# A change to a kernel

A Trainium2 kernel in Tile. Each change is traced through the code before it is run; then its result is given, and at the end why.

## The inputs

From the reference program:

~~~python
D_MODEL = 1024
BATCH = 1
SEQ = 256
DEPTH = 1
GRID_W = 64
CTX_LEN = 256
ATTN_WIDTH = 512
N_HEADS = 8
N_KV_HEADS = 2
HEAD_DIM = ATTN_WIDTH // N_HEADS
KV_REP = N_HEADS // N_KV_HEADS
KV_WIDTH = N_KV_HEADS * HEAD_DIM
CONV_WIDTH = D_MODEL - ATTN_WIDTH
CONV_HEADS = 8
CONV_K = 3
MIX_WIDTH = ATTN_WIDTH + CONV_WIDTH
IN_COLS = ATTN_WIDTH + 2 * KV_WIDTH + 3 * CONV_WIDTH
ROPE_THETA = 10000.0
ROPE_AXIS_DIM = HEAD_DIM // 2
ROPE_FREQS = ROPE_AXIS_DIM // 2
Q_BLOCK = 128
N_GROUPS = 4
EXPERTS_PER_GROUP = 8
N_EXPERTS = N_GROUPS * EXPERTS_PER_GROUP
TOP_K = 2
D_EXPERT = 768
MOE_BLOCK = 128
N_MOD = 6
EPS = 1e-6
N_META = 16
CHUNK = 128
PAD = CHUNK - N_META
RET_HEADS = 4
RET_DK = D_MODEL // RET_HEADS
RET_DV = 2 * RET_DK
SB_HEADS = D_MODEL // 64
SB_DH = 64
D_FF = -(-8 * D_MODEL // (3 * 256)) * 256
ROPE_BASE = 10000.0
NORM_EPS = 1e-6
GN_EPS = 1e-5
PROJ_WIDTH = sum(PROJ_SPLIT)
_drawn_inputs = setup_inputs
def setup_inputs(seed=0):
    out = dict(first_inputs(seed))
    for name, value in second_inputs(seed + 1).items():
        if name != "x":
            out[name + "_2"] = value
    return out
def setup_inputs(seed=0):
    import zlib
    import numpy as np
    out = dict(_drawn_inputs(seed))
    spreads = {}
    factors = {'norm1_g': 3.33,
     'q_norm_g': 8.0,
     'k_norm_g': 6.264,
     'attn_out_g': 4.248,
     'conv_out_g': 7.474,
     'norm2_g': 3.214,
     'norm_mix_post_2': 3.342,
     'norm_ffn_pre_2': 3.456,
     'norm_ffn_post_2': 4.617}
    for name, (base, spread) in spreads.items():
        noise = np.random.default_rng([zlib.crc32(name.encode()), seed]).standard_normal(out[name].shape)
        drawn = base * np.exp(spread * noise) if base else spread * noise
        out[name] = __import__('jax').numpy.asarray(drawn.astype(out[name].dtype))
    for name, factor in factors.items():
        out[name] = (out[name] * factor).astype(out[name].dtype)
    return out
~~~

## The kernel

This version passes the check below. Parts that the changes do not touch are left out, as marked.

~~~python
import math
from contextlib import ExitStack
import numpy as np
import concourse.bass as bass
import concourse.tile as tile
from concourse import mybir
from concourse._compat import with_exitstack
F32 = mybir.dt.float32
F32R = mybir.dt.float32r
BF = mybir.dt.bfloat16
AF = mybir.ActivationFunctionType
ALU = mybir.AluOpType
AX = mybir.AxisListType
PSUM = bass.MemoryType.PSUM
D = 1024
NE = 32
DE = 768
CAP = 32
EPS = 1e-6
GN_EPS = 1e-5
PIECE = 1024
RN = 3072
RB = 6
RB2 = 6
def weave(dense, steps, at=None):
    def cost(f):
        return getattr(f, "cost", 1.0)
    if at is None:
        sd, ss = sum(map(cost, dense)), sum(map(cost, steps))
        at, i, cd, cs = [], 0, cost(dense[0]), 0.0
        for st in steps:
            while i < len(dense) - 1 and cd / sd <= cs / ss:
                i += 1
                cd += cost(dense[i])
            at.append(i)
            cs += cost(st)
    j = 0
    while j < len(steps) and at[j] < 0:
        steps[j]()
        j += 1
    for i, d in enumerate(dense):
        d()
        while j < len(steps) and at[j] <= i:
            steps[j]()
            j += 1
    for st in steps[j:]:
        st()
def costs(c, f):
    f.cost = c
    return f
PK = {
# ... lines 52 to 58 stand in the diff
@with_exitstack
def block_pair_kernel(ctx: ExitStack, tc: tile.TileContext, A, out, dbg=None, stop=None):
    nc = tc.nc
    V, S, T, SP = nc.vector, nc.scalar, nc.tensor, nc.sync
    dbg = dbg or {}
    def dump(name, ap):
        if name in dbg:
            SP.dma_start(dbg[name], ap)
    const = ctx.enter_context(tc.tile_pool(name="const", bufs=1))
    mid_stack = ctx.enter_context(ExitStack())
    raw = ctx.enter_context(tc.tile_pool(name="raw", bufs=RB))
    hlp = [None, PIECE]
    PO = nc.gpsimd
    cnt = [0]
    def nm(s):
        cnt[0] += 1
        return f"{s}_{cnt[0]}"
    extra = {"pool": None, "n": 0}
    def raw_tile():
        pool = raw
        if extra["pool"]:
            pool = extra["pool"] if extra["n"] % (RB + RB2) >= RB else raw
            extra["n"] += 1
        return pool.tile([128, RN], F32, tag="raw", name=nm("raw"))
    def load_raw(src, n=RN):
        t = raw_tile()
        SP.dma_start(t[:, :n], src)
        return t[:, :n]
    def kview(ap, k):
        return ap.rearrange("p (k n) -> p k n", k=k)
    def split_w(ap, shape):
        n = int(np.prod(shape))
        h = hlp[0].tile([128, hlp[1]], F32R, tag="wh", name=nm("wh"))
# ... lines 92 to 95 left out
        S.activation(hv, ap, AF.Copy)
        V.tensor_sub(lv, ap, hv)
        return hv, lv
    def pk_load(name, pool, eng):
        n = sum(int(np.prod(sh)) for _, sh in PK[name])
        t = pool.tile([128, n], F32, tag=name, name=name, bufs=1)
        eng.dma_start(t, A[name])
        parts, o = {}, 0
        for p, sh in PK[name]:
            n = int(np.prod(sh))
            parts[p] = t[:, o:o + n] if len(sh) == 1 else kview(t[:, o:o + n], sh[0])
            o += n
        return parts
    def bcast_row(ap, n):
        return bass.AP(tensor=ap.tensor, offset=ap.offset, ap=[[0, 128], [1, n]])
    def rms_scale(pool, ss, m, n, P=128, eps=EPS):
        bf = 1 if m > 64 else 2
        v = pool.tile([P, m], F32, tag=f"rms_v{m}", name=nm("rv"), bufs=bf)
        r = pool.tile([P, m], F32, tag=f"rms_r{m}", name=nm("rr"), bufs=bf)
        t = pool.tile([P, m], F32, tag=f"rms_t{m}", name=nm("rt"), bufs=bf)
        V.tensor_scalar(v, ss, 1.0 / n, eps, op0=ALU.mult, op1=ALU.add)
        S.activation(t, v, AF.Ln)
        S.activation(r, t, AF.Exp, scale=-0.5)
        V.tensor_mul(t, r, r)
        V.tensor_mul(t, t, v)
        V.tensor_scalar(t, t, -0.5, 1.5, op0=ALU.mult, op1=ALU.add)
        V.tensor_mul(r, r, t)
        return r
    S.preload_act_table_set("natural_log_exp_and_others")
    pk = pk_load("pk_a", const, SP)
    ident, cc, n1g, bsel = pk["ident"], pk["cc"], pk["norm1_g"], pk["bsel"][:4]
    x_sb = const.tile([128, 2, D], F32, tag="x_sb", name="x_sb")
    mid = mid_stack.enter_context(tc.tile_pool(name="mid", bufs=1, side="right"))
# ... lines 129 to 134 stand in the diff
    with ExitStack() as p1:
        big = p1.enter_context(tc.tile_pool(name="big", bufs=1, side="right"))
        sm = p1.enter_context(tc.tile_pool(name="sm", bufs=2, side="right"))
        hlp[:] = [p1.enter_context(tc.tile_pool(name="hl1", bufs=2, side="right")), PIECE]
        pq = p1.enter_context(tc.tile_pool(name="pq", bufs=8, space=PSUM))
        def bank(shape):
            t = pq.tile([128, 512], F32, tag="pq", name=nm("pq"))
            v = t[:shape[0], :int(np.prod(shape[1:]))]
            return kview(v, shape[1]) if len(shape) == 3 else v
        sc = sm.tile([128, 8, 2], F32, tag="sc", name="sc")
        S.activation(sc, cc, AF.Exp, scale=-1.0)
        V.tensor_scalar(sc, sc, 1.0, None, op0=ALU.add)
        V.reciprocal(sc, sc)
        cst = sm.tile([128, 8, 32], F32, tag="cst", name="cst", bufs=1)
        V.memset(cst, 0.0)
        V.tensor_mul(cst[:, :, 0:2], sc, cc)
        x_raw = {}
        def load_tok(src, name, keep):
            for t in range(2):
                xt = keep[:, t, :]
                SP.dma_start(xt, src[t * 128:(t + 1) * 128, :])
                x_raw[name, t] = xt
        modp, bm = {}, {}
        hcs = [slice(0, 512), slice(512, 1024)]
        def bias_load(G, eng):
            bm[G] = sm.tile([4, 256], F32, tag="bmod", name=nm("bmod"))
            eng.dma_start(bm[G], A["b_mod"][:, G])
        bias_load(0, SP)
        load_tok(A["x"], "x", x_sb)
        pkb = pk_load("pk_b", sm, PO)
        def mod_unit(G, u):
            def f():
                if u == 0:
                    modp[G] = bank([128, 256])
                    if G:
                        bias_load(G, PO)
                po = modp[G]
                kn = min(3, 8 - 3 * u)
                rt = kview(load_raw(A["w_mod"][G][:, u * RN:u * RN + kn * 1024], kn * 1024), 4 * kn)
                if u == 0:
                    for c in range(4):
                        T.matmul(po[32 * c:32 * c + 32], bsel[:, c], bm[G], start=True, stop=False,
                                 tile_position=(0, 32 * c))
                for k in range(kn):
                    for c in range(4):
                        T.matmul(po[32 * c:32 * c + 32], cst[:, 3 * u + k], rt[:, 4 * k + c], start=False,
                                 stop=(3 * u + k == 7), tile_position=(0, 32 * c))
                if u == 2:
                    mr = sm.tile([128, 256], F32, tag="mrow", name=nm("mrow"))
                    V.tensor_copy(mr, po)
                    modp[G] = mr
            return costs(1.5, f)
        def mod_row(G, use):
            def f():
                for hf in range(2):
                    pb = bank([128, 512])
                    for c in range(2):
                        p = 32 * (2 * hf + c)
                        T.matmul(pb[:, c * 256:(c + 1) * 256], ident[:, p:p + 1].to_broadcast([128, 128]), modp[G],
# ... lines 194 to 199 stand in the diff
                xnT[name] = t8("T" + name)
            dst, xt = xnT[name], x_raw[name, t]
            xn = sm.tile([128, D], F32, tag="xn", name=nm("xn"), bufs=1)
            ss = sm.tile([128, 1], F32, tag="ss", name=nm("ss"))
            S.activation(xn, xt, AF.Square, accum_out=ss)
            r = rms_scale(sm, ss, 1, D)
            V.tensor_scalar(xn, xt, r, None, op0=ALU.mult)
            xv = xn.rearrange("p (q j) -> p j q", j=8)
            for g in range(2):
                pt = bank([128, 4, 128])
                for j in range(4):
                    T.transpose(pt[:, j], xv[:, 4 * g + j], ident)
                S.activation(dst[:, 4 * g:4 * g + 4, t * 128:(t + 1) * 128], pt, AF.Copy)
        norm_T("x", 0)
        norm_T("x", 1)
        def mod_cols(hf):
            pcol = bank([128, 2, 128])
            for jj in range(2):
                T.transpose(pcol[:, jj], modp[hf][:, jj * 128:(jj + 1) * 128], ident)
            cl = sm.tile([128, 2, 4, 2], F32, tag="cols", name=nm("cols"))
            pv = pcol.rearrange("p j (c m) -> p c j m", c=4)
            for i in range(2):
                for b in range(2):
                    V.tensor_copy(cl[:, 0, 2 * b:2 * b + 2, i], pv[:, b, :, i])
                    V.scalar_tensor_tensor(cl[:, 1, 2 * b:2 * b + 2, i], pv[:, 2 + b, :, i], 1.0,
                                           n1g[:, 4 * hf + 2 * b:4 * hf + 2 * b + 2], op0=ALU.add, op1=ALU.mult)
            return cl
        load_tok(A["ctx"], "c", c_raw)
        for u in range(3):
            mod_unit(0, u)()
        rt_q, rt_k = [sm.tile([128, 2, 2, 64], F32, tag=f"rt_{n}", name=f"rt_{n}", bufs=1) for n in "qk"]
        for i, tb in enumerate((rt_q, rt_k)):
            for j, src in enumerate((pkb["cosF"], pkb["sinS"])):
                V.tensor_mul(tb[:, j], src, pkb["qkg"][:, 2 * i + j, None, :].to_broadcast([128, 2, 64]))
# ... lines 234 to 236 left out
        AS = mid.tile([128, 2, D], F32, tag="AS", name="AS")
        A2b, sh2b = AS[:, 0], AS[:, 1]
        n2g = sm.tile([128, D], F32, tag="xn", name="n2g", bufs=1)
        def use_copy(dst):
            return lambda pb, cs: S.activation(dst()[:, cs], pb, AF.Copy)
        def use_scale(pb, cs):
            V.scalar_tensor_tensor(A2b[:, cs], pb, 1.0, n2g[:, cs], op0=ALU.add, op1=ALU.mult)
# ... lines 244 to 247 left out
        def modulate(k, name):
# ... lines 249 to 252 left out
            V.tensor_scalar(src, src, sc_, sh, op0=ALU.mult, op1=ALU.add)
            V.tensor_sub(hL[name][:, k], src, hH[name][:, k])
        qk_ps = [bank([128, 512]) for _ in range(2)]
        kv_ps = [bank([128, 256]) for _ in range(2)]
        kvc_ps = [bank([128, 256]) for _ in range(2)]
        for hf in range(2):
            rt = kview(load_raw(A["w_in"][0][:, hf * RN:(hf + 1) * RN]), 4)
# ... lines 260 to 262 left out
            ahead_w = [split_w(rt[:, k], (768,)) for k in range(1)]
            cols[hf] = mod_cols(hf)
            for k in range(4):
# ... lines 266 to 268 left out
                if k < 3:
                    ahead_w.append(split_w(rt[:, k + 1], (768,)))
# ... lines 271 to 285 left out
        ssq = sm.tile([128, 24], F32, tag="ssq", name="ssq")
        for t in range(2):
            S.activation(ks[:, t], kvc_ps[t][:, 0:128], AF.Copy)
            S.activation(ks[:, 2 + t], kv_ps[t][:, 0:128], AF.Copy)
            S.activation(vs[:, t], kvc_ps[t][:, 128:256], AF.Copy)
            S.activation(vs[:, 2 + t], kv_ps[t][:, 128:256], AF.Copy)
            S.activation(qs[:, t], qk_ps[t], AF.Copy)
        kv = ks.rearrange("p t (h d) -> p (t h) d", d=64)
        r24 = {}
        def k_sq():
            sqk = sm.tile([128, 512], F32, tag="ropt", name="sqk", bufs=1)
            S.activation(sqk, ks.rearrange("p t c -> p (t c)"), AF.Square)
            V.tensor_reduce(ssq[:, 16:24], sqk.rearrange("p (h d) -> p h d", d=64), axis=AX.X, op=ALU.add)
        def q_sq():
            for t in range(2):
                sqt = sm.tile([128, 512], F32, tag="ropt", name=nm("sqt"), bufs=1)
                S.activation(sqt, qs[:, t], AF.Square)
                V.tensor_reduce(ssq[:, 8 * t:8 * t + 8], sqt.rearrange("p (h d) -> p h d", d=64), axis=AX.X, op=ALU.add)
        def norms():
            r = rms_scale(sm, ssq, 24, 64)
            V.tensor_mul(kv, kv, r[:, 16:24, None].to_broadcast([128, 8, 64]))
            r24["q"] = sm.tile([128, 16], F32, tag="rq8", name="rq8", bufs=1)
            V.tensor_scalar(r24["q"], r[:, 0:16], 0.125, None, op0=ALU.mult)
            V.tensor_mul(kv[:, 0:4], kv[:, 0:4], pkb["qkg"][:, 2, None, :].to_broadcast([128, 4, 64]))
        def rope(xt, t, n, tb):
            tmp = sm.tile([128, 512], F32, tag="ropt", name=nm("ropt"), bufs=1)
            xv = xt.rearrange("p (h a s f) -> p h a s f", a=2, s=2, f=16)
# ... lines 313 to 315 left out
            for s in range(2):
                V.tensor_mul(tv[:, :, :, s], xv[:, :, :, 1 - s],
                             sv[:, None, :, s].to_broadcast([128, h, 2, 16]))
            xf = xt.rearrange("p (h d) -> p h d", d=64)
            V.tensor_mul(xf, xf, tb[:, 0, t, None, :].to_broadcast([128, h, 64]))
# ... lines 321 to 324 left out
        def k_T():
            pt = bank([128, 4, 128])
            for b in range(4):
                T.transpose(pt[:, b], ks[:, b], ident)
            S.activation(kview(kT, 4), pt, AF.Copy)
        def q_rope(t):
            return lambda: rope(qs[:, t], t, 512, rt_q)
        def q_T(t):
            def f():
                pt = bank([128, 4, 128])
                for b in range(4):
                    T.transpose(pt[:, b], qs[:, t, b * 128:(b + 1) * 128], ident)
                S.activation(qT[:, :, t * 128:(t + 1) * 128], pt, AF.Copy)
            return f
        cw, cog, aog, selh, selhT = (pkb[n] for n in ("conv_w", "conv_out_g", "attn_out_g", "selh", "selhT"))
        cv = big.tile([128, 4, 256], F32, tag="cv", name="cv")
        prs = {}
        vpad = sm.tile([128, 258], F32, tag="vpad", name="vpad", bufs=1)
        V.memset(vpad, 0.0)
        cvt = {}
        def conv_unit(ch, w3):
            def f():
# ... lines 347 to 350 left out
                po = bank([128, 256])
# ... lines 352 to 355 left out
                if w3 < 2:
                    sb = sm.tile([128, 256], F32, tag=f"cv{w3}", name=nm("cvs"), bufs=1)
                    S.activation(sb, po, AF.Copy)
# ... lines 359 to 362 left out
                y = sm.tile([128, 256], F32, tag="cvq", name=nm("cvy"), bufs=1)
                V.tensor_scalar(y, vpad[:, 0:256], cw[:, ch, 0:1], None, op0=ALU.mult)
                V.scalar_tensor_tensor(y, vpad[:, 1:257], cw[:, ch, 1:2], y, op0=ALU.mult, op1=ALU.add)
                V.scalar_tensor_tensor(y, vpad[:, 2:258], cw[:, ch, 2:3], y, op0=ALU.mult, op1=ALU.add)
                V.tensor_mul(cv[:, ch], gb_, y)
            return costs(2.6, f)
        mHL = {}
        def head_sq(src, name):
            prs[name] = bank([8, 256])
            for b in range(4):
                sq = sm.tile([128, 256], F32, tag="cvq", name=nm("cvq"), bufs=1)
                S.activation(sq, src[:, b], AF.Square)
                T.matmul(prs[name], selh[:, b], sq, start=(b == 0), stop=(b == 3))
        def head_r(name):
            prs[name] = rms_scale(sm, prs[name], 256, 1, P=8)
        def head_norm(src, name, g, b0, b):
# ... lines 379 to 382 left out
            pb = bank([128, 256])
            T.matmul(pb, selhT[:8, b], prs[name], start=True, stop=True)
            V.scalar_tensor_tensor(src[:, b], src[:, b], g[:, b:b + 1], pb, op0=ALU.mult, op1=ALU.mult)
            S.activation(mH[:, b0 + b], src[:, b], AF.Copy)
            V.tensor_sub(mL[:, b0 + b], src[:, b], mH[:, b0 + b])
        at = {}
        def sm_S(g, t, i):
            def f():
                gp = slice(g * 64, (g + 1) * 64)
                po = bank([128, 512])
                T.matmul(po, qT[gp, i, t * 128:(t + 1) * 128], kT[gp, :], start=True, stop=True)
                mx = sm.tile([128, 1], F32, tag="mx", name=nm("mx"), bufs=3)
                V.tensor_reduce(mx, po, axis=AX.X, op=ALU.max)
                rq = r24["q"][:, t * 8 + 2 * i + g:t * 8 + 2 * i + g + 1]
                V.tensor_scalar(mx, mx, rq, -1.0, op0=ALU.mult, op1=ALU.mult)
                Pt = sm.tile([128, 512], F32, tag="Pm", name=nm("Pm"), bufs=2)
                sm_ = sm.tile([128, 1], F32, tag="smx", name=nm("smx"), bufs=3)
                S.activation(Pt, po, AF.Exp, bias=mx, scale=rq, accum_out=sm_)
                V.reciprocal(sm_, sm_)
                V.tensor_scalar(Pt, Pt, sm_, None, op0=ALU.mult)
                at[g, t, i] = Pt
            return f
        def sm_T(g, t, i):
            def f():
# ... lines 407 to 409 left out
                pt = bank([128, 4, 128])
                for b in range(4):
                    T.transpose(pt[:, b], Pt[:, b * 128:(b + 1) * 128], ident)
                if i % 2:
                    S.activation(at[g, t][:, :, i], pt, AF.Copy)
                else:
                    V.tensor_copy(at[g, t][:, :, i], pt)
            return f
        def sm_V(t):
            def f():
                if "aT" not in at:
                    at["aT"] = big.tile([128, 4, 256], F32, tag="qs", name="aT")
                po = bank([128, 4, 128])
                for b in range(4):
                    for g in range(2):
                        gp = slice(g * 64, (g + 1) * 64)
                        T.matmul(po[gp], vs[:, b, gp], at[g, t][:, b], start=(b == 0), stop=(b == 3),
                                 tile_position=(0, 64 * g))
                S.activation(at["aT"][:, :, t * 128:(t + 1) * 128], po, AF.Copy)
            return f
        PO.dma_start(n2g, bcast_row(A["norm2_g"], D))
        gt1 = {}
        def gt1_tile():
            if not gt1:
                gt1["t"] = big.tile([128, D], F32, tag="Lx", name="gt1b")
            return gt1["t"]
        row_units = []
        for G, use in ((3, use_copy(lambda: sh2b)), (4, use_scale), (5, use_copy(lambda: gt2b))):
            row_units += [mod_unit(G, u) for u in range(3)] + [mod_row(G, use)]
        g1_units = [mod_unit(2, u) for u in range(3)] + [mod_row(2, use_copy(gt1_tile))]
        conv_units = [conv_unit(ch, w3) for ch in range(4) for w3 in range(3)]
        heads = [(g, t, i) for t in range(2) for g in range(2) for i in range(4)]
        steps = []
        for n, hd in enumerate(heads + [None, None]):
            if hd:
                steps.append(sm_S(*hd))
            if n >= 2:
                hp = heads[n - 2]
                steps.append(sm_T(*hp))
                if hp[0] == 1 and hp[2] == 3:
                    steps.append(sm_V(hp[1]))
# ... lines 451 to 458 stand in the diff
        pss = [bank([128, 512]) for _ in range(4)]
        wo = {}
        def w_out_mm(kk, w_, t):
            tk = slice(t * 128, (t + 1) * 128)
            wh, wl = w_
            for a, w, st, sp in ((mHL["H"], wh, kk == 0, False), (mHL["H"], wl, False, False),
                                 (mHL["L"], wh, False, kk == 7)):
                for n in range(2):
                    T.matmul(pss[2 * t + n], a[:, (kk + 4) % 8, tk], w[:, n * 512:(n + 1) * 512], start=st, stop=sp)
        def x_new(t):
            for n in range(2):
                cs = hcs[n]
                tm = sm.tile([128, 512], F32, tag="ropt", name=nm("tm"), bufs=1)
                V.tensor_mul(tm, pss[2 * t + n], gt1b[:, cs])
                V.tensor_add(x_sb[:, t, cs], x_sb[:, t, cs], tm)
            sq = sm.tile([128, D], F32, tag="xn", name=nm("sq"), bufs=1)
            S.activation(sq, x_sb[:, t], AF.Square, accum_out=ss2[:, t:t + 1])
        def w_out(kk):
            def f():
                if kk % 3 == 0:
                    kn = min(3, 8 - kk)
                    wo["t"] = kview(load_raw(A["w_out"][:, kk * 1024:(kk + kn) * 1024], kn * 1024), kn)
                w = split_w(wo["t"][:, kk % 3], (1024,))
                for t in range(2):
                    if kk == 6:
                        wo["w"] = w
                    elif kk == 7:
                        w_out_mm(6, wo["w"], t)
                        w_out_mm(7, w, t)
                        x_new(t)
                    else:
                        w_out_mm(kk, w, t)
            return f
        weave([w_out(kk) for kk in range(8)],
              [lambda: head_sq(at["aT"], "a"), lambda: head_r("a")] +
              [lambda b=b: head_norm(at["aT"], "a", aog, 0, b) for b in range(4)], [-1, 0, 1, 1, 2, 2])
        dump("xnew", x_sb)
    s0 = ctx.enter_context(tc.tile_pool(name="s0", bufs=1))
    def rows_load(*names):
        t = s0.tile([128, 2, D], F32, tag="rows", name=nm("rows"))
        for i, n in enumerate(names):
            PO.dma_start(t[:, i], bcast_row(A[n], D))
        return [t[:, i] for i in range(len(names))]
    moe_stack = ctx.enter_context(ExitStack())
    mo = moe_stack.enter_context(tc.tile_pool(name="mo", bufs=1))
    ps = moe_stack.enter_context(tc.tile_pool(name="ps", bufs=1, space=PSUM))
    def ps_(shape, n, bufs):
        t = ps.tile([128, n], F32, tag=f"ps{n}", name=nm("ps"), bufs=bufs)
        v = t[:shape[0], :int(np.prod(shape[1:]))]
        return kview(v, shape[1]) if len(shape) == 3 else v
    def ps1(shape):
        return ps_(shape, 512, 4)
    def ps2(shape):
        return ps_(shape, 1024, 2)
    W = mo.tile([128, 2, NE], F32, tag="W", name="W")
# ... lines 514 to 550 stand in the diff
            return ap[:, :, None].to_broadcast([128, 2, n])
        def first_max(vals, n, name, mx):
            V.tensor_reduce(mx, vals, axis=AX.X, op=ALU.max)
            eq = small([2, n], name + "q")
            for t in range(2):
                V.scalar_tensor_tensor(eq[:, t], vals[:, t], mx[:, t:t + 1], rev[:, 8 - n:], op0=ALU.is_ge, op1=ALU.mult)
            m2 = small([2], name + "m")
            V.tensor_reduce(m2, eq, axis=AX.X, op=ALU.max)
            oh = small([2, n], name + "o")
            V.tensor_tensor(oh, eq, bc(m2, n), op=ALU.is_equal)
            return oh
        gl = lg[:, :, 0:4]
        gm = small([2], "gm")
        ohg = first_max(gl, 4, "g", gm)
        ge = small([2, 4], "ge")
        V.tensor_sub(ge, gl, bc(gm, 4))
        S.activation(ge, ge, AF.Exp)
        gw = small([2], "gw")
        V.tensor_reduce(gw, ge, axis=AX.X, op=ALU.add)
        V.reciprocal(gw, gw)
        el4 = small([2, 4, 8], "el4")
        V.tensor_mul(el4, lg[:, :, 4:36].rearrange("p t (g j) -> p t g j", g=4),
                     ohg[:, :, :, None].to_broadcast([128, 2, 4, 8]))
        el = small([2, 8], "el")
        V.tensor_reduce(el, el4.rearrange("p t g j -> p t j g"), axis=AX.X, op=ALU.add)
        m1, m2 = small([2], "m1"), small([2], "m2")
        oh1 = first_max(el, 8, "a", m1)
        el2 = small([2, 8], "el2")
        V.scalar_tensor_tensor(el2, oh1, -3.0e38, el, op0=ALU.mult, op1=ALU.add)
        oh2 = first_max(el2, 8, "b", m2)
        p2 = small([2], "p2")
# ... lines 582 to 584 left out
        V.tensor_scalar(w1, p2, 1.0, None, op0=ALU.add)
# ... lines 586 to 593 left out
        gb = ohg[:, :, :, None].to_broadcast([128, 2, 4, 8])
        SEL = small([2, NE], "SEL")
        SELb = small([2, NE], "SELb", BF)
        V.tensor_mul(SEL.rearrange("p t (g j) -> p t g j", g=4), gb, wk[:, :, None, :].to_broadcast([128, 2, 4, 8]))
        V.tensor_copy(SELb, SEL)
        V.tensor_mul(W.rearrange("p t (g j) -> p t g j", g=4), gb, wj[:, :, None, :].to_broadcast([128, 2, 4, 8]))
        rp = ps1([128, 3, NE])
        T.matmul(rp[:, 0], tri, SELb[:, 0], start=True, stop=True)
        T.matmul(rp[:, 1], oneb, SELb[:, 0], start=True, stop=False)
        T.matmul(rp[:, 1], tri, SELb[:, 1], start=False, stop=True)
# ... lines 604 to 610 left out
        V.scalar_tensor_tensor(W_over, rank, float(CAP), W, op0=ALU.is_ge, op1=ALU.mult)
        V.scalar_tensor_tensor(rk2, SEL, -4096.0, rank, op0=ALU.mult, op1=ALU.add)
    dump("W", W)
# ... lines 614 to 617 left out
    def gather(q):
        P = mw.tile([128, 2, 4, CAP], F32, tag="P", name=nm("P"))
        PW = mw.tile([128, 2, 4, CAP], F32, tag="PW", name=nm("PW"))
        qs_ = slice(4 * q, 4 * q + 4)
        for t in range(2):
            V.tensor_tensor(P[:, t], iom[:, None, :].to_broadcast([128, 4, CAP]),
                            rk2[:, t, qs_, None].to_broadcast([128, 4, CAP]), op=ALU.is_equal)
            V.tensor_tensor(PW[:, t], P[:, t], W[:, t, qs_, None].to_broadcast([128, 4, CAP]), op=ALU.mult)
        px = ps2([128, 8, 128])
        for j in range(8):
            for t in range(2):
                xv = hx2[:, t].rearrange("p (q j) -> p j q", j=8)
                T.matmul(px[:, j], xv[:, j], P[:, t].rearrange("p e s -> p (e s)"), start=(t == 0), stop=(t == 1))
        X = Xs[:, q % 2]
        S.activation(X[:, 0:4], px[:, 0:4], AF.Copy)
        V.tensor_copy(X[:, 4:8], px[:, 4:8])
        pw = ps1([128, 2, 128])
        for t in range(2):
            T.transpose(pw[:, t], PW[:, t].rearrange("p e s -> p (e s)"), ident)
        PWT = mw.tile([128, 2, 128], F32, tag="PWT", name=nm("PWT"), bufs=2)
        S.activation(PWT, pw, AF.Copy)
# ... lines 639 to 653 left out
    def turn(h):
        hv = h.rearrange("p (q b) -> p b q", b=3)
        pt = ps1([128, 3, 128])
        for b in range(3):
            T.transpose(pt[:, b], hv[:, b], ident)
        hT = mw.tile([128, 3, 128], F32, tag="hT", name=nm("hT"), bufs=2)
        S.activation(hT, pt, AF.Copy)
# ... lines 661 to 674 left out
    def scatter(PWT, Y):
        for t in range(2):
            po = ps2([128, 2, 512])
            for n in range(2):
                T.matmul(po[:, n], PWT[:, t], Y[:, n * 512:(n + 1) * 512], start=True, stop=True)
            V.tensor_add(x_sb[:, t], x_sb[:, t], po.rearrange("p n f -> p (n f)"))
# ... lines 681 to 693 left out
    def over_capacity():
        xT = kview(raw_tile()[:, :2048], 8)
        for t in range(2):
            xv = hx2[:, t].rearrange("p (q j) -> p j q", j=8)
            pt = ps2([128, 8, 128])
            for j in range(8):
                T.transpose(pt[:, j], xv[:, j], ident)
            V.tensor_copy(xT[:, :, t * 128:(t + 1) * 128], pt)
# ... lines 702 to 705 left out
        with tc.For_i(0, NE, 1) as e:
            V.tensor_copy(wc[:, :, None], W_over[:, :, bass.ds(e, 1)])
            py = [ps2([128, 2, 512]) for _ in range(2)]
            for b in range(6):
                pg = []
                for w, wt in (("w_gate", wts[0]), ("w_up", wts[1])):
# ... lines 712 to 715 left out
                    for k in range(8):
                        T.matmul(po, wv[:, k], xT[:, k], start=(k == 0), stop=(k == 7))
# ... lines 718 to 725 left out
            for t in range(2):
                V.scalar_tensor_tensor(tm, py[t].rearrange("p n f -> p (n f)"), wc[:, t:t + 1], gt2b,
                                       op0=ALU.mult, op1=ALU.mult)
                V.tensor_add(x_sb[:, t], x_sb[:, t], tm)
    row_a, row_b = rows_load("final_g", "norm_mix_pre_2")
    pkd = pk_load("pk_d", s0, PO)
    Ys = mid.tile([128, 2, D], F32, tag="AS", name="Ys")
    groups = {0: gather(0)}
    hTs, sg, h = {}, None, None
    def out_unit(e):
        q = e // 4
        expert_out(hTs[e // 2], e, Ys[:, q % 2])
        if e % 4 == 3:
            scatter(groups.pop(q)[1], Ys[:, q % 2])
            if q == NQ // 2 - 1:
# ... lines 741 to 743 left out
                with tc.If(top > CAP):
# ... lines 745 to 760 left out
    dump("xmoe", x_sb)
# ... lines 762 to 764 left out
    s2 = ctx.enter_context(tc.tile_pool(name="s2", bufs=1, reuse_waits="tile"))
# ... lines 766 to 777 left out
    def s2_small(m, P=128):
        return s2.tile([128, m], F32, tag=f"s{m}", name=nm("s"), bufs=4)[:P]
    def to_T(xn, P, c0):
        for g in range(2):
            pt = pp([128, 4, P])
            for j in range(4):
                jj = 4 * g + j
                T.transpose(pt[:, j], xn[:P, jj * 128:(jj + 1) * 128], ident[:P, :P])
            js = slice(4 * g, 4 * g + 4)
            S.activation(hT[:, js, c0:c0 + P], pt, AF.Copy)
            V.tensor_sub(hTl[:, js, c0:c0 + P], pt, hT[:, js, c0:c0 + P])
# ... lines 789 to 793 left out
    V.scalar_tensor_tensor(junk[:16], meta[:16], rm, row_b[:16], op0=ALU.mult, op1=ALU.mult)
# ... lines 795 to 797 left out
    for t in range(2):
        xt = x_sb[:, t]
# ... lines 800 to 806 left out
        r2 = rms_scale(s2, sa, 1, D)
        V.tensor_mul(r2, r2, r1)
        xn = s2.tile([128, D], F32, tag="junk", name=nm("xn"), bufs=2)
        V.scalar_tensor_tensor(xn, xt, r2, row_b, op0=ALU.mult, op1=ALU.mult)
        to_T(xn, 128, 16 + 128 * t)
        V.tensor_scalar(xt, xt, r1, None, op0=ALU.mult)
    dump("fb", x_sb)
    def proj_T(blk, x0, n, K=8, act=None, po=None):
        aH, aL = act if act else (hT, hTl)
        wh, wl = split_w(blk, (K, 128))
# ... lines 817 to 848 left out
        S.activation(dst, src, AF.Exp, scale=-1.0)
        S.activation(dst, dst, AF.Ln, bias=1.0)
        S.activation(dst, dst, AF.Exp, scale=-1.0)
    yret = s0.tile([128, 8, 256], F32, tag="rows", name="yret")
    ysb = s2.tile([128, 8, 256], F32, tag="ysb", name="ysb")
    with ExitStack() as rs:
        rp = rs.enter_context(tc.tile_pool(name="rp", bufs=1, reuse_waits="tile"))
# ... lines 856 to 859 left out
        for dst, src in ((tr_, junk[:, 0:128]), (mb, junk[:, 128:256]), (trm, junk[:, 256:384]), (idr, ident)):
            V.tensor_copy(dst, src)
        V.tensor_scalar(none, ident, 0.0, -1.0, op0=ALU.mult, op1=ALU.add)
        nhead = rp.tile([128, 224], F32R, tag="nhead", name="nhead")
        V.tensor_scalar(nhead, cosr[:, 0:224], 0.0, None, op0=ALU.mult)
        V.tensor_copy(nhead[:, 96:128], none[:, 0:32])
        def rot(pa, pb, c0, n, o):
            c, s_ = cosr[:, c0:c0 + n], sinr[:, c0:c0 + n]
            for i, (f0, f1, op) in enumerate(((c, s_, ALU.subtract), (s_, c, ALU.add))):
                tt = rp.tile([128, 544], F32, tag="rt", name=nm("rt"))
                t1, t2 = tt[:, 0:272], tt[:, 272:544]
                V.tensor_mul(t1[:, :n], pa, f0)
                V.tensor_mul(t2[:, :n], pb, f1)
                V.tensor_tensor(o[:, i, :n], t1[:, :n], t2[:, :n], op=op)
        def ret_units(h):
# ... lines 875 to 900 left out
            def v(i, part):
                def f():
# ... lines 903 to 906 left out
                    if part:
                        cs = slice(i * 256, (i + 1) * 256)
                        for t in range(2):
                            S.activation(R["vt"][:, t, cs], po[t], AF.Copy)
# ... lines 911 to 936 left out
            def av(t):
                def f():
# ... lines 939 to 949 left out
                    V.tensor_scalar(y, py, mv[:, 0:1], r, op0=ALU.subtract, op1=ALU.mult)
# ... lines 951 to 953 left out
            def tr(t):
                def f():
# ... lines 956 to 958 left out
                    pt = pp([128, 4, 128])
                    for b in range(4):
                        T.transpose(pt[:, b], R["y", t][:, b * 128:(b + 1) * 128], ident)
                    ts_ = slice(t * 128, (t + 1) * 128)
                    S.activation(R["yH"][:, :, ts_], pt, AF.Copy)
                    V.tensor_sub(R["yL"][:, :, ts_], pt, R["yH"][:, :, ts_])
                return f
            def ro(cb):
                def f():
                    if cb % 4 == 0:
                        R["ro"] = kview(load_raw(A["w_ret_out_2"][h, cb // 4], 2048), 4)
                    c0 = (cb % 4) * 128
                    po = proj_T(R["ro"][:, :, c0:c0 + 128], 0, 256, K=4, act=(R["yH"], R["yL"]))
                    if h == 0:
                        S.activation(yret[:, cb], po, AF.Copy)
# ... lines 974 to 976 left out
            dense = [q0, q1, k0, k1, v(0, 0), v(0, 1), v(1, 0), v(1, 1), g(0, 0), g(0, 1), g(1, 0), g(1, 1)]
            return dense, [scores, av(0), av(1), tr(0), tr(1)], [ro(c) for c in range(8)]
        def log_sig(z, w, ss):
# ... lines 980 to 985 left out
            V.scalar_tensor_tensor(sp_, z, 0.0, t, op0=ALU.max, op1=ALU.add)
            V.tensor_sub(e, z, sp_)
            S.activation(sh, sp_, AF.Copy)
            V.tensor_sub(sl, sp_, sh)
            return (sh, sl), e
        def sb_units(g):
# ... lines 992 to 998 left out
            def q(b):
                def f():
                    if b == 0:
                        R["q"] = rp.tile([128, 2, 256], F32, tag="q", name=nm("sq"), bufs=2)
                    S.activation(R["q"][:, b, 0:256], proj_T(tile_(0)[:, :, b * 128:b * 128 + 128], 16, 256),
                                 AF.Copy, scale=0.125)
                return f
            def k(b):
                def f():
# ... lines 1008 to 1010 left out
                    S.activation(R["k"][:, b], proj_T(blk, 0, 272), AF.Copy)
                return f
            def v(part):
                def f():
# ... lines 1015 to 1018 left out
                    if part:
# ... lines 1020 to 1022 left out
                        for t in range(2):
                            S.activation(vt[:, t, 0:256], po[t], AF.Copy)
# ... lines 1025 to 1031 left out
            def zm():
# ... lines 1033 to 1037 left out
                R["sm"], R["em"] = log_sig(z, w, rp.tile([128, 544], F32R, tag="rt", name=nm("zs")))
            def zm2():
                R["am"] = pp([128, 256])
                for s_ in R["sm"]:
                    T.matmul(R["am"], trm, s_, start=(s_ is R["sm"][0]), stop=False)
# ... lines 1043 to 1083 left out
            def pm_():
# ... lines 1085 to 1089 left out
                for b in range(2):
                    S.activation(yH[:, b], R["y"][b], AF.Copy)
                    V.tensor_sub(yL[:, b], R["y"][b], yH[:, b])
                R["yH"], R["yL"] = yH, yL
            def ro(cb):
                def f():
                    if cb == 0:
                        R["ro"] = kview(load_raw(A["w_sb_out_2"][g], 2048), 2)
                    po = proj_T(R["ro"][:, :, cb * 128:(cb + 1) * 128], 0, 256, K=2, act=(R["yH"], R["yL"]))
                    if g == 0:
                        S.activation(ysb[:, cb], po, AF.Copy)
# ... lines 1101 to 1103 left out
            dense = [q(0), q(1), k(0), k(1), v(0), v(1)]
            attn = [zm, z(0), zm2, z(1), suf(0), z(2), suf(1), pv(0), z(3), suf(2), suf(3), sm_, pv(1), pm_]
            return dense, attn, [ro(c) for c in range(8)]
# ... lines 1107 to 1137 left out
        held = []
# ... lines 1139 to 1158 left out
    def add_normed(po, rg, t):
# ... lines 1160 to 1166 left out
        for n in range(2):
            cs = slice(n * 512, (n + 1) * 512)
            V.scalar_tensor_tensor(tm[:, cs], po[n], r, rg[:, cs], op0=ALU.mult, op1=ALU.mult)
            V.tensor_add(x_sb[:, t, cs], x_sb[:, t, cs], tm[:, cs])
    NF = 22
    with ExitStack() as rs:
# ... lines 1173 to 1175 left out
        for cb in range(8):
            V.tensor_add(yret[:, cb], yret[:, cb], ysb[:, cb])
            S.activation(mH[:, cb], yret[:, cb], AF.Copy)
            V.tensor_sub(mL[:, cb], yret[:, cb], mH[:, cb])
        row_a, row_b = rows_load("norm_mix_post_2", "norm_ffn_pre_2")
        def mixed(po, t):
            add_normed(po, row_a, t)
            sa = s2_small(1)
            junk = sumsq(x_sb[:, t], 128, sa)
            r = rms_scale(s2, sa, 1, D)
            V.scalar_tensor_tensor(junk, x_sb[:, t], r, row_b, op0=ALU.mult, op1=ALU.mult)
# ... lines 1187 to 1189 left out
    dump("h2", x_sb)
    row_a, = rows_load("norm_ffn_post_2")
    with ExitStack() as rs:
# ... lines 1193 to 1202 left out
        for fb in range(NF):
# ... lines 1204 to 1207 left out
            S.activation(fH[:, fb], sg, AF.Copy)
# ... lines 1209 to 1212 left out
        def finish(po, t):
            add_normed(po, row_a, t)
            for n in range(2):
                cs = slice(n * 512, (n + 1) * 512)
                SP.dma_start(out[t * 128:(t + 1) * 128, cs], x_sb[:, t, cs])
        tok_out(loads, NF, fH, fL, 0, 3, finish)
def pack(inputs):
    g = {k: np.asarray(v) for k, v in inputs.items()}
    f = np.float32
    P = {}
    P["x"] = g["x"].reshape(256, D)
    P["ctx"] = g["ctx"].reshape(256, D)
    P["cc"] = np.stack([g["c"].reshape(128, 8), g["c_ctx"].reshape(128, 8)], -1)
    wm = g["w_mod"].reshape(128, 8, 6, D)
    bm = g["b_mod"].reshape(6, D)
    perm = (np.arange(128)[None, :] * 8 + np.arange(8)[:, None]).reshape(-1)
    wm = np.concatenate([wm[:, :, :2][..., perm], wm[:, :, 2:]], 2)
    bm = np.concatenate([bm[:2][:, perm], bm[2:]], 0)
    def halves(w):
        w = w.reshape(w.shape[:-2] + (6, 4, 256))
        first = [np.concatenate([w[..., 0, 2 * i:2 * i + 2, :], w[..., 1, 2 * i:2 * i + 2, :]], -2) for i in range(2)]
        return np.stack(first + [w[..., i, :, :] for i in range(2, 6)], -3)
    P["w_mod"] = halves(wm).transpose(2, 0, 1, 3, 4).reshape(6, 128, 8192)
    P["b_mod"] = halves(bm).transpose(1, 0, 2)
    P["norm1_g"] = g["norm1_g"].reshape(128, 8)
    wi = g["w_in"].reshape(128, 8, 2304)
    hp = [0, 4, 1, 5, 2, 6, 3, 7]
    wq = wi[:, :, :512].reshape(128, 8, 8, 64)[:, :, hp].reshape(128, 8, 512)
    c0 = np.concatenate([wq, wi[:, :, 512:768]], 2)
    cvw = wi[:, :, 768:].reshape(128, 8, 3, 4, 128).transpose(3, 0, 1, 2, 4).reshape(4, 128, RN)
    P["w_in"] = c0.reshape(1, 128, 6144)
    P["w_conv"] = cvw
    sw = np.arange(64).reshape(2, 2, 16)[:, ::-1].reshape(64)
    qg, kg = g["q_norm_g"].reshape(64), g["k_norm_g"].reshape(64)
    P["qkg"] = np.tile(np.stack([qg, qg[sw], kg, kg[sw]]), (128, 1, 1))
    P["conv_w"] = g["conv_w"].reshape(3, 4, 128).transpose(2, 1, 0)
    P["conv_out_g"] = g["conv_out_g"].reshape(4, 128).T
    P["attn_out_g"] = g["attn_out_g"].reshape(2, 4, 64).transpose(0, 2, 1).reshape(128, 4)
    wo = g["w_out"].reshape(2, 2, 4, 64, D)
# ... lines 1252 to 1258 stand in the diff
    for n in ("final_g", "norm_mix_post_2", "norm_ffn_post_2", "norm_mix_pre_2", "norm_ffn_pre_2"):
        P[n] = g[n].reshape(D)
    P["meta_tokens_2"] = g["meta_tokens_2"].reshape(16, D)
    def blocks(w):
        K, n = w.shape[1], w.shape[2] // 128
        return np.concatenate([w[:, :, i * 128:min(i + 3, n) * 128].reshape(128, -1) for i in range(0, n, 3)], 1)
    w2 = g["w_in_2"].reshape(8, 128, 11264).transpose(1, 0, 2)
    rq, rk, rv, rg, sq, sk, sv, ga, gb = np.split(w2, np.cumsum([1024, 1024, 2048, 2048, 1024, 1024, 1024, 1024]), axis=2)
    wr = []
    for h in range(4):
        q_, k_ = rq[:, :, h * 256:h * 256 + 256], rk[:, :, h * 256:h * 256 + 256]
        v_, g_ = rv[:, :, h * 512:h * 512 + 512], rg[:, :, h * 512:h * 512 + 512]
        parts = [np.concatenate([q_, k_[:, :, :128]], 2), np.concatenate([k_[:, :, 128:], v_[:, :, :256]], 2),
                 v_[:, :, 256:], g_[:, :, :256], g_[:, :, 256:]]
        wr.append(np.concatenate([p.reshape(128, -1) for p in parts], 1))
    P["w_ret"] = np.stack(wr)
    ws = []
    for i in range(4):
        s_ = slice(i * 256, (i + 1) * 256)
        parts = [np.concatenate([sq[:, :, s_], sk[:, :, s_][:, :, :128]], 2),
                 np.concatenate([sk[:, :, s_][:, :, 128:], sv[:, :, s_]], 2)]
        ws.append(np.concatenate([p.reshape(128, -1) for p in parts], 1))
    P["w_sb"] = np.stack(ws)
    P["w_gates"] = blocks(np.concatenate([ga, gb], 2))
    P["w_ret_out_2"] = g["w_ret_out_2"].reshape(4, 4, 128, 2, 512).transpose(0, 3, 2, 1, 4).reshape(4, 2, 128, 2048)
    P["w_sb_out_2"] = g["w_sb_out_2"].reshape(4, 2, 128, D).transpose(0, 2, 1, 3).reshape(4, 128, 2048)
    P["w_out_2"] = g["w_out_2"].reshape(8, 128, D).transpose(1, 0, 2).reshape(128, 8192)
    wf = g["w_ffn_in_2"].reshape(8, 128, 2, 22, 128).transpose(1, 0, 3, 2, 4).reshape(128, 8, 5632)
    P["w_ffn_in_2"] = blocks(wf)
    P["w_ffn_out_2"] = g["w_ffn_out_2"].reshape(22, 128, D).transpose(1, 0, 2).reshape(128, 22 * D)
# ... lines 1289 to 1292 left out
    lg = np.log1p(-(2.0 ** (-5.0 - np.arange(4, dtype=np.float64))))
    pos = np.arange(272)
    df = pos[None, :] - pos[:, None]
    dec = np.where(df >= 0, np.exp(lg[:, None, None] * np.maximum(df, 0)), 0.0) / 16.0
    dec = dec.astype(f)[:, :, 16:]
    P["dx"] = np.concatenate([dec[:, 16:144], dec[:, 144:272, 128:]], 2).transpose(1, 0, 2)
# ... lines 1299 to 1301 left out
    lm = np.zeros((128, 128), f)
# ... lines 1303 to 1305 left out
    P["rev8"] = np.tile(np.arange(8, 0, -1, dtype=f), (128, 1))
    P["iota_m"] = np.tile(np.arange(CAP, dtype=f) - f(4096), (128, 1))
    P["tri_lt"] = np.triu(np.ones((128, 128), f), 1)
    P["ident"] = np.eye(128, dtype=f)
    bs = np.zeros((4, 4, 32), f)
# ... lines 1311 to 1322 left out
    sh = np.zeros((128, 4, 8), f)
# ... lines 1324 to 1328 left out
    for name, parts in PK.items():
        cols = []
        for p, sh in parts:
            c = np.zeros((128,) + sh, f)
            c[:P[p].shape[0]] = P[p]
            cols.append(c.reshape(128, -1))
        P[name] = np.concatenate(cols, 1)
# ... lines 1336 to 1352 left out
~~~

## The check

Each version is built for the chip and then run in the instruction-level simulator with its race detector on. The run must end, and the outputs must be finite and agree with the reference within bounds. A version can fail by a data race, a semaphore race, a deadlock, NaN or inf, wrong values, a read of memory that it has not written, or a refusal by the build. The simulator fills memory that was never written with NaN and refuses most reads of bytes that still belong to an earlier tile. Tile gives a tile its slot at its first write; tiles of one tag take their slots in the order in which the code first writes them, while other ready work may be reordered; a deadlock over slots is found when the kernel is built.

## Change 1, to the kernel above

~~~diff
--- before.py
+++ after.py
@@ -52,7 +52,7 @@
     "pk_a": (("ident", (128,)), ("cc", (8, 2)), ("norm1_g", (8,)), ("bsel", (4, 32))),
     "pk_b": (("conv_w", (4, 3)), ("conv_out_g", (4,)), ("attn_out_g", (4,)), ("selh", (4, 8)), ("selhT", (4, 128)),
              ("cosF", (2, 64)), ("sinS", (2, 64)), ("qkg", (4, 64))),
-    "pk_c": (("w_rt", (8, 64)), ("rev8", (8,)), ("iota_m", (CAP,)), ("tri_lt", (128,))),
+    "pk_c": (("w_rt", (8, 64)), ("rev8", (8,)), ("iota_m", (CAP,)), ("tri_lt", (128,)), ("norm2_c", (8,))),
     "pk_d": (("cosr", (272,)), ("sinr", (272,))),
     "pk_e": (("ntri", (128,)), ("mbias", (128,)), ("ntri_m", (128,))),
 }
@@ -129,6 +129,8 @@
     c_raw = mid.tile([128, 2, D], F32, tag="AS", name="c_raw")
     gt2b = mid.tile([128, D], F32, tag="gt2b", name="gt2b")
     pkc = pk_load("pk_c", mid, PO)
+    wr, rev, iom = pkc["w_rt"], pkc["rev8"], pkc["iota_m"]
+    brow = mid.tile([128, 36], F32, tag="brow", name="brow")
     ss2 = mid.tile([128, 2], F32, tag="ss2", name="ss2")
     def t8(name):
         return mid.tile([128, 8, 256], F32, tag="T8", name=name, bufs=2)
@@ -194,6 +196,23 @@
                                  start=True, stop=True)
                     use(pb, hcs[hf])
             return costs(1.8, f)
+        def mod_col(G):
+            pt = bank([128, 2, 128])
+            for jj in range(2):
+                T.transpose(pt[:, jj], modp[G][:, jj * 128:(jj + 1) * 128], ident)
+            return pt.rearrange("p j (c m) -> p c j m", c=4)[:, :, :, 0]
+        cols2 = sm.tile([128, 2, 8], F32, tag="cols2", name="cols2", bufs=1)
+        def shift_col():
+            V.tensor_copy(cols2[:, 0].rearrange("p (c j) -> p c j", c=4), mod_col(3))
+        def scale_col():
+            V.scalar_tensor_tensor(cols2[:, 1].rearrange("p (c j) -> p c j", c=4), mod_col(4), 1.0,
+                                   pkc["norm2_c"].rearrange("p (c j) -> p c j", c=4), op0=ALU.add, op1=ALU.mult)
+        def router_prep():
+            pb = bank([128, 64])
+            for j in range(8):
+                T.matmul(pb, cols2[:, 0, j:j + 1].to_broadcast([128, 128]), wr[:, j], start=(j == 0), stop=(j == 7))
+            V.tensor_copy(brow, pb[:, 0:36])
+            V.tensor_mul(wr, wr, cols2[:, 1, :, None].to_broadcast([128, 8, 64]))
         xnT = {}
         def norm_T(name, t):
             if t == 0:
@@ -451,8 +470,8 @@
         prep = [k_sq, q_sq, norms, k_rope, k_T, q_rope(0), q_T(0), q_rope(1), q_T(1)]
         dense = []
         for i, c in enumerate(conv_units):
-            dense += [c] + row_units[i:i + 1]
-        dense += [lambda: head_sq(cv, "c"), g1_units[0], lambda: head_r("c"), g1_units[1]]
+            dense += [c] + row_units[i:i + 1] + ([shift_col] if i == 3 else [scale_col] if i == 7 else [])
+        dense += [lambda: head_sq(cv, "c"), g1_units[0], lambda: head_r("c"), g1_units[1], router_prep]
         dense += [lambda b=b: head_norm(cv, "c", cog, 4, b) for b in range(4)] + g1_units[2:]
         weave(dense, prep + steps)
         gt1b = gt1["t"]
@@ -514,37 +533,32 @@
     W_over = mo.tile([128, 2, NE], F32, tag="W_over", name="W_over")
     cmax = mo.tile([128, 1], mybir.dt.int32, tag="cmax", name="cmax")
     rk2 = mo.tile([128, 2, NE], F32, tag="rk2", name="rk2")
-    iom = pkc["iota_m"]
     hx2 = t8("hx2").rearrange("p a b -> p (a b)").rearrange("p (t d) -> p t d", t=2)
     with ExitStack() as rs:
         ro = rs.enter_context(tc.tile_pool(name="ro", bufs=1, side="right"))
-        wr, rev, trif = pkc["w_rt"], pkc["rev8"], pkc["tri_lt"]
         tri = ro.tile([128, 128], BF, tag="tri", name="tri")
-        V.tensor_copy(tri, trif)
+        V.tensor_copy(tri, pkc["tri_lt"])
         oneb = ro.tile([128, 128], BF, tag="oneb", name="oneb")
         V.memset(oneb, 1.0)
-        hx2T = ro.tile([128, 8, 256], F32, tag="hx2T", name="hx2T")
+        xT = ro.tile([128, 8, 256], F32, tag="xT", name="xT")
         lgp = [ps1([64, 128]) for _ in range(2)]
         lp = ps1([128, 2, 64])
         lgT = ro.tile([64, 2, 128], F32, tag="lgT", name="lgT")
         lg = ro.tile([128, 2, 36], F32, tag="lg", name="lg")
         for t in range(2):
+            pt = ps2([128, 8, 128])
+            for j in range(8):
+                T.transpose(pt[:, j], x_sb[:, t, j * 128:(j + 1) * 128], ident)
+            S.activation(xT[:, 0:4, t * 128:(t + 1) * 128], pt[:, 0:4], AF.Copy)
+            V.tensor_copy(xT[:, 4:8, t * 128:(t + 1) * 128], pt[:, 4:8])
+            for j in range(8):
+                T.matmul(lgp[t], wr[:, j], xT[:, j, t * 128:(t + 1) * 128], start=(j == 0), stop=(j == 7))
             r2 = rms_scale(ro, ss2[:, t:t + 1], 1, D)
             V.scalar_tensor_tensor(hx2[:, t], x_sb[:, t], r2, A2b, op0=ALU.mult, op1=ALU.mult)
             V.tensor_add(hx2[:, t], hx2[:, t], sh2b)
-            xv = hx2[:, t].rearrange("p (q j) -> p j q", j=8)
-            pt = ps2([128, 8, 128])
-            for j in range(8):
-                T.transpose(pt[:, j], xv[:, j], ident)
-            for g in range(2):
-                (S.activation if g else V.tensor_copy)(hx2T[:, 4 * g:4 * g + 4, t * 128:(t + 1) * 128],
-                                                       pt[:, 4 * g:4 * g + 4], *([AF.Copy] if g else []))
-            for j in range(8):
-                T.matmul(lgp[t], wr[:, j], hx2T[:, j, t * 128:(t + 1) * 128], start=(j == 0), stop=(j == 7))
             V.tensor_copy(lgT[:, t], lgp[t])
             T.transpose(lp[:, t], lgT[:, t], ident[:64, :64])
-            V.tensor_copy(lg[:, t], lp[:, t, 0:36])
-        dump("hx2", hx2)
+            V.scalar_tensor_tensor(lg[:, t], lp[:, t, 0:36], r2, brow, op0=ALU.mult, op1=ALU.add)
         def small(shape, name, dt=F32):
             return ro.tile([128] + shape, dt, tag=name, name=name)
         def bc(ap, n):
@@ -1252,7 +1266,9 @@
     wo = np.stack([wo[1].reshape(4, 128, D), wo[0].transpose(1, 0, 2, 3).reshape(4, 128, D)])
     P["w_out"] = wo.reshape(8, 128, D).transpose(1, 0, 2).reshape(128, 8192)
     P["norm2_g"] = g["norm2_g"].reshape(D)
-    P["w_rt"] = np.concatenate([g["w_group"].reshape(128, 8, 4), g["w_router"].reshape(128, 8, 32), np.zeros((128, 8, 28), f)], 2)
+    rt = np.concatenate([g["w_group"].reshape(8, 128, 4), g["w_router"].reshape(8, 128, 32), np.zeros((8, 128, 28), f)], 2)
+    P["w_rt"] = rt.transpose(1, 0, 2)
+    P["norm2_c"] = g["norm2_g"].reshape(8, 128).T
     P["w_gate"] = g["w_gate"].reshape(NE, D, DE)
     P["w_up"] = g["w_up"].reshape(NE, D, DE)
     P["w_down"] = g["w_down"].reshape(NE, DE, D)
~~~

### Trace

1. Hunks in order.
   - `PK`: `pk_c` gains `norm2_c`, 8 columns, growing from 680 to 688 floats.
   - Setup: `wr, rev, iom` are bound early, and `brow` [128,36] is added in `mid`.
   - Phase 1: new `mod_col`, `cols2` [128,2,8] in `sm` (bufs=1), `shift_col`, `scale_col` and `router_prep`. They use `pq` banks, and `router_prep` overwrites `wr` in place.
   - Schedule: `shift_col` at i=3, `scale_col` at i=7, `router_prep` after `g1_units[1]`.
   - Router: raw `x_sb` is transposed into `xT`, logits become `lp * r2 + brow`, and the old `hx2` transposes go.
   - `pack`: `w_rt` changes row layout, and `norm2_c` is added.

2. Is the algebra the same? Before, logits were (x·r2·A2 + sh2)·Wr, with A2 = (1+scale)·g. Now `wr` becomes A2·Wr, `lgp` holds Σ x·A2·Wr, and `scalar_tensor_tensor(lg[:, t], lp[:, t, 0:36], r2, brow, op0=ALU.mult, op1=ALU.add)` gives r2·Σ + sh2·Wr. `r2` is a per-token scalar and tokens sit on partitions in `lp`, so factoring it out is valid. The two forms agree up to fp32 rounding.

3. Do the feature layouts agree?
   - `rt` is (8,128,64) transposed to (128,8,64), so `wr[p,j]` is feature 128j+p. `norm2_c = reshape(8,128).T` puts the same feature at [p,j].
   - `xT[p,j,tok]` comes from `x_sb[:, t, j * 128:(j + 1) * 128]`: feature 128j+p again. Values: j=0 gives p, j=3 gives 384+p, j=7 gives 896+p.
   - The old stride-8 layout survives only in `gather` and `over_capacity`, which read `hx2` with their own `(q j)` view and do not touch `wr`.

4. Do the modulation columns follow the same map? For G≥2, `halves` keeps `w[..., i, :, :]`, four chunks c of 256. The matmuls write `po[32 * c:32 * c + 32]`, with row 32c+0 being the first condition (`cc` stacks `c` first). The `perm` reordering touches only G 0 and 1. Transposing slice jj gives `pt[p, jj, 32c+m]` = feature 256c+128jj+p = 128(2c+jj)+p.
   The view `p j (c m) -> p c j m` at m=0, stored as `(c j)` with c=4, has index 2c+jj. First c=0,jj=0 is block 0; c=1,jj=1 is block 3; last c=3,jj=1 is block 7. The map matches step 3. G=3 feeds `sh2b` and G=4 feeds `use_scale`, so shift and scale are not swapped.

5. Is `modp[G]` the SBUF row when read? `row_units` 0–2 are the units of G=3, and unit 2 does `modp[G] = mr`; index 3 is its `mod_row`. `shift_col` follows at i=3. Units of G=4 are 4–6 and `mod_row` is 7, followed by `scale_col` at i=7. The closures run inside `weave` in dense order, so the dict holds `mr` both times. `mrow` has bufs=2, and G=5's row waits for the release of G=3's row, whose last reader `shift_col` is already issued.
   Are all 128 rows of `mr` written? `cst[:, k]` is 32 wide with zeros beyond 2, so each of the four matmul groups fills 32 partitions, and no unwritten byte reaches the transposes.

6. `router_prep`: does the bias use the unscaled weights? Eight matmuls read `wr[:, j]` with stationary `cols2[:, 0, j:j+1].to_broadcast([128, 128])`, giving Σ sh·w on every output partition. Only afterwards does `V.tensor_mul(wr, wr, ...)` write. Tile tracks write-after-read, so V waits on the PE. `cols2` halves were written at i=3 and i=7, before this entry. `wr` itself came by DMA through `pk_load("pk_c", mid, PO)`, a tracked write. The router's later `T.matmul(lgp[t], wr[:, j], ...)` reads the scaled values.

7. Operand legality. `shift_col` copies PSUM to SBUF on VectorE. `scale_col` has one PSUM tensor and one SBUF tensor, both [128,4,2]. The new `lg` instruction has one PSUM input, one SBUF input and a pointer scalar. The Trainium skill's PSUM page allows at most one tensor input from PSUM for VectorE, which all three satisfy. Transposes are fp32 [128,128] with the fp32 identity. Output widths are 64 or 128 fp32, within a bank.

8. PSUM slots in phase 1. `bank` rotates 8 tiles. Could an added tile close a cycle? `modp[2]` holds one bank from `g1_units[0]` to `g1_units[2]`; `prs["c"]` is released at `head_r("c")`, before `router_prep`. The new `pb` needs only `cols2` and `wr`, both from earlier entries, and is read by one copy. `mod_col` banks likewise depend on an earlier `mrow` and are read at once.
   One woven step deserves a look: `Pm` has bufs=2 while the third `sm_S` precedes the first `sm_T`, so a `po` bank can stay live until that `sm_T` runs. Live tiles then are that `po`, `modp`, and `pt` for `sm_T`, about three of eight. The new tiles retire without that chain, so no cycle closes.

9. Does moving `weave` positions break order? Three cost-1.0 entries shift `at`, but steps keep their mutual order, `aT` is consumed only by the second `weave`, and every step runs before `weave` returns. Shared rotating tags are tracked by Tile.

10. Router PSUM: `ps512` has 4 slots, `ps1024` has 2, that is 4 + 4 = 8 banks. Live are `lgp` two and `lp` one, leaving a slot for `rp`, as before. `pt[:, 0:4]` is bank one, read by ScalarE; `pt[:, 4:8]` is bank two, read by VectorE: different banks. In `lp`, the second transpose and the first read share a bank; Tile orders that pair.

11. Lifetimes. `r2` for t=0 is now read until `lg[:, 0]`; tag `rms_r1` has bufs=2 and only two calls are visible in this pool at that point. `brow` lies in `mid`, still open since `Ys` is taken from it later. `x_sb` is written by `x_new` before the transposes, a tracked dependency. `xT` has `hx2T`'s size; `over_capacity` has its own local `xT`. Both halves of `xT` are written for each t before its matmuls.

12. Space: 64 + 144 + 32 bytes per partition, some 256 after padding. Pool totals cannot be formed from the printed lines. Lines 1336–1352 are left out; the printed `PK` loop reads `P["norm2_c"]`, which exists with 128 rows.

13. Weighing: every layout agrees and each new read has a prior tracked writer. The riskiest new access is the in-place `wr` scaling after the bias matmuls, closed by the program order inside `router_prep` and Tile's dependency. The remaining doubts are a near-tie in expert choice flipped by rounding and the unseen space total. The forecast is a pass.

Verdict before the run: it passes the check (chance of passing: 88 in 100).

### Result

The version passed the check.

## Why change 1 passed

A near version deadlocked:

~~~text
DeadlockException: Deadlock detected!
Tile mrow_207_1345 (needed by I-1346, InstTensorCopy from kernel.py::186) is waiting for a slot of tag 'mrow' of pool 'sm' (bufs=2); all of that tag's slots are held by mrow_154_1067, mrow_98_789.
Tile raw_328_2028 (needed by I-2029, InstDMACopy from kernel.py::85) is waiting for a slot of tag 'raw' of pool 'raw' (bufs=6); all of that tag's slots are held by raw_237_1456, raw_246_1500, raw_260_1576, raw_275_1630, raw_289_1710, raw_296_1760.
Tile wh_285_1684 (needed by I-1686, InstActivation from kernel.py::96) is waiting for a slot of tag 'wh' of pool 'hl1' (bufs=2); all of that tag's slots are held by wh_276_1632, wh_281_1658.
[cut]
~~~

From that version to this one:

~~~diff
--- before.py
+++ after.py
@@ -471,6 +471,6 @@
         dense = []
         for i, c in enumerate(conv_units):
-            dense += [c] + row_units[i:i + 1]
-        dense += [lambda: head_sq(cv, "c"), shift_col, scale_col, g1_units[0], lambda: head_r("c"), g1_units[1], router_prep]
+            dense += [c] + row_units[i:i + 1] + ([shift_col] if i == 3 else [scale_col] if i == 7 else [])
+        dense += [lambda: head_sq(cv, "c"), g1_units[0], lambda: head_r("c"), g1_units[1], router_prep]
         dense += [lambda b=b: head_norm(cv, "c", cog, 4, b) for b in range(4)] + g1_units[2:]
         weave(dense, prep + steps)
~~~

The easiest place to break was the lifetime of the `mrow` rows. `mod_unit` allocates `mr` with tag `mrow` from `sm`, whose pool has `bufs=2`, and `mod_col(G)` adds a later reader of `modp[G]`. A slot is free only after the last reader of its tile.

The line that keeps it right is `dense += [c] + row_units[i:i + 1] + ([shift_col] if i == 3 else [scale_col] if i == 7 else [])`. `row_units[3]` is `mod_row` for G=3 and `row_units[7]` for G=4, so each column read directly follows the row's other use. When G=5's unit 2 (`row_units[10]`) writes the third row, every reader of G=3's row has already been issued.

In the near version `shift_col` and `scale_col` stood after `head_sq(cv, "c")`, behind all of `row_units`. G=3's and G=4's rows were then both still to be read when G=5's `V.tensor_copy(mr, po)` needed a slot. The message fits: `mrow_207_1345`, needed by an `InstTensorCopy`, waits while `mrow_154_1067` and `mrow_98_789` hold both slots. That these are G=5, G=4 and G=3 is likely; the message prints no G. The stalled `raw` and `wh` tiles are likely consequences. The slot rule comes from the message and the code.

On a chip. No chip run of this version is shown, and a pass in the simulator leaves that open.

The trace in hindsight. The forecast was right. Step 5 decided it: G=5's row waits for G=3's, "whose last reader `shift_col` is already issued". That is exactly what the near version broke.

Step 8 is right in "The new `pb` needs only `cols2` and `wr`, both from earlier entries, and is read by one copy", though that alone is not a full proof that no cycle closes. Step 11 says of `rms_r1` "has bufs=2": `bf = 1 if m > 64 else 2` with m=1 gives 2, correct. The "only" of step 3 holds for readers of `hx2`; `norm_T` also keeps a `(q j)` view, of `xn`, which does not touch the router. 

The pass settles step 12's space total and step 13's near-tie doubt for this check's inputs. Step 12 rested on unprinted pool sizes, and step 8's "about three of eight" was an estimate.

To carry over. When a change adds a later reader to a tile from a rotating tag, count the first writes of that tag from that tile's own up to the new reader. If they exceed the tag's `bufs`, and one of those writes finds every slot of the tag held by a tile that is still to be read, expect a deadlock at the build unless such a read can be scheduled earlier.
